# A change to a kernel

A Trainium2 kernel in raw Bass. Each change is traced through the code before it is run; then its result is given, and at the end why.

## The inputs

From the reference program:

~~~python
D_MODEL = 1024
BATCH = 1
SEQ = 512
DEPTH = 2
CHUNK = 64
N_MIXERS = 2
N_CONV_LAYERS = (DEPTH + 1) // 2
N_SSD_LAYERS = DEPTH // 2
N_MOD = 6
EPS = 1e-6
SC_WIDTH = 3
M_EXPAND = 2
M_D_INNER = M_EXPAND * D_MODEL
M_HEAD_DIM = 64
M_N_HEADS = M_D_INNER // M_HEAD_DIM
M_N_GROUPS = 8
M_HEADS_PER_GROUP = M_N_HEADS // M_N_GROUPS
M_D_STATE = 128
M_CONV_WIDTH = 4
M_CONV_DIM = M_D_INNER + 2 * M_N_GROUPS * M_D_STATE
M_IN_DIM = M_D_INNER + M_CONV_DIM + M_N_HEADS
SSD_CHUNK = CHUNK
D_FF = -(-8 * D_MODEL // (3 * 256)) * 256
DEPTH_2 = 1
PLE_DIM = 256
GM_WIDTH = 512
GM_GROUPS = 8
GM_CHUNK = 128
HG_HEADS = 4
HG_KEY = 128
HG_VAL = 128
HG_CHUNK = 64
HG_KW = HG_HEADS * HG_KEY
HG_VW = HG_HEADS * HG_VAL
IN_SPLITS = [GM_WIDTH, GM_WIDTH, HG_KW, HG_KW, HG_VW, HG_VW, D_MODEL, D_MODEL]
IN_COLS = sum(IN_SPLITS)
N_GROUPS = 4
EXP_PER_GROUP = 8
N_EXPERTS = N_GROUPS * EXP_PER_GROUP
TOP_K = 2
D_EXPERT = 512
MOE_BLOCK = 128
_drawn_inputs = setup_inputs
def setup_inputs(seed=0):
    out = dict(first_inputs(seed))
    for name, value in second_inputs(seed + 1).items():
        if name != "x":
            out[name + "_2"] = value
    return out
def setup_inputs(seed=0):
    import zlib
    import numpy as np
    out = dict(_drawn_inputs(seed))
    spreads = {}
    factors = {'m_conv_b': 3.434,
     'm_norm_g': 93.281,
     'gm_ln_g_2': 37.984,
     'gm_ln_b_2': 63.894,
     'hg_lb_param_2': 8.0,
     'hg_norm_g_2': 3.04,
     'g_ple_2': 20.112,
     'gm_b_sp_2': 3.502}
    for name, (base, spread) in spreads.items():
        noise = np.random.default_rng([zlib.crc32(name.encode()), seed]).standard_normal(out[name].shape)
        drawn = base * np.exp(spread * noise) if base else spread * noise
        out[name] = __import__('jax').numpy.asarray(drawn.astype(out[name].dtype))
    for name, factor in factors.items():
        out[name] = (out[name] * factor).astype(out[name].dtype)
    return out
~~~

## The kernel

This version passes the check below. Parts that the changes do not touch are left out, as marked.

~~~python
from contextlib import ExitStack
import concourse.bass as bass
from concourse import mybir
F32 = mybir.dt.float32
F32R = mybir.dt.float32r
BF16 = mybir.dt.bfloat16
I32 = mybir.dt.int32
ALU = mybir.AluOpType
ACT = mybir.ActivationFunctionType
AX = mybir.AxisListType.X
P = 128
T = 512
TT = T // P
D = 1024
DT = D // P
FF = 2816
FT = FF // P
INNER = 2048
SG = 8
SH = 32
SC = T // P
GW = 512
HC = 64
NE = 32
DE = 512
BK = 64
OVB = 15
NB = NE + OVB
EPS = 1e-6
BIG = 1e30
KB = 1024
class Stream:
    def __init__(self, eng, own):
        self.eng, self.own, self.count, self.last = eng, own, {}, None
    def send(self, ins, sem=None):
        if isinstance(sem, tuple):
            ins.then_inc(sem[0], 1)
            self.last = sem
            return
        sem = self.own if sem is None else sem
        ins.then_inc(sem, 1)
        self.count[id(sem)] = self.count.get(id(sem), 0) + 1
        self.last = (sem, self.count[id(sem)])
    def settle(self):
        if self.last:
            self.eng.wait_ge(*self.last)
    def link(self, ins, sem=None):
        self.send(ins, sem)
        self.settle()
def bc(ap, shape):
    return ap.broadcast_to(shape)
def plan():
    groups, ring = [], []
    def grp(kind, j, w, c, nk, k0=0, c2=None, **kw):
        ring.append(("grp", len(groups)))
        groups.append(dict(kind=kind, j=j, w=w, c=c, nk=nk, k0=k0, c2=c2, **kw))
    ada = iter(range(48))
    def ada_next(n=1):
        for _ in range(n):
            u = next(ada, None)
            if u is not None:
                ring.append(("ada", u))
# ... lines 63 to 73 left out
    def ffn(i):
        for half, (p0, p1) in enumerate(((0, 6), (6, 11))):
            for j in range(p0, p1):
                grp("ffn_g", j - p0, f"f_w_in{i}", 256 * j, 8)
                ada_next()
                grp("ffn_u", j - p0, f"f_w_in{i}", FF + 256 * j, 8)
                ada_next()
            for j in range(4):
                grp(("y_first", "y_last")[half], j, f"f_w_out{i}", 256 * j, 2 * (p1 - p0), 2 * p0, src="mid")
                ada_next()
# ... lines 84 to 101 left out
    for j in range(2):
        grp("hg_f", j, "w_in_2", 3 * GW + 256 * j, 8)
        grp("hg_q", j, "w_in_2", 2 * GW + 256 * j, 8)
        if j == 0:
            for jj in range(2):
                grp("hg_og", jj, "w_in_2", 5 * GW + 256 * jj, 8)
    for j in range(4):
        grp("gate_a", j, "w_in_2", 6 * GW + 256 * j, 8)
# ... lines 110 to 134 left out
C_MCONV, C_ADAB, C_MCONVB = 0, 128, 224
C_NG, C_ACONV, C_MNG, C_GMIX, C_GFFN, C_COND = 256, 320, 344, 360, 368, 376
C_LB, C_HGN, C_GPLE, C_GFIN, C_END = 384, 392, 396, 404, 412
def build(nc, I, out, last_group=None, probe=None):
# ... lines 139 to 145 left out
    NG = len(groups)
# ... lines 147 to 149 left out
    W = {"a_w_in": I["a_w_in"][0], "a_w_out": I["a_w_out"][0], "m_w_in": I["m_w_in"][0], "m_w_out": I["m_w_out"][0],
# ... lines 151 to 153 left out
    with ExitStack() as ctx:
        base = (nc.sbuf_base + 31) // 32 * 32
        ctx.enter_context(nc.sbuf_tensor("arena", [P, (nc.sbuf_usable_end - base) // 4 - 16], F32))
        def at(name, kb, shape, dt=F32):
            return nc.alloc_sbuf_tensor_at(name, shape, dt, offset=base + int(kb * KB))
# ... lines 159 to 188 left out
        S = at("S", 189, [P, 3, 256])
# ... lines 190 to 210 left out
        HS = at("HS", 104, [P, 7, P])
# ... lines 212 to 243 left out
        pt_lo = at("pt_lo", 92, [P, 2, T], F32R)
        otok = at("otok", 64, [P, 4, D])
        off = [201.0]
        def const(name, shape, dt=F32):
            n = 2 if dt == BF16 else 4
            for k in shape[1:]:
                n *= k
            t = at(name, off[0], shape, dt)
            off[0] += (n + 31) // 32 * 32 / KB
            return t
        ident = const("ident", [P, P])
        ones = const("ones", [P, P])
        tri = const("tri", [P, P])
        stri = const("stri", [P, P])
        identb = const("identb", [P, P], BF16)
        negb = const("negb", [P, P], BF16)
        cols = const("cols", [P, C_END])
        mod = const("mod", [P, 96])
        sco = const("sco", [P, 4, DT])
        gco = const("gco", [P, 4, DT])
        wdt = const("wdt", [P, DT, SH])
        dtb = const("dtb", [P, SH])
        ahead = const("ahead", [P, SH])
        dsk = const("dsk", [P, 16])
        epsc = const("epsc", [P, 1])
        zero = const("zero", [P, 1])
        sil = const("sil", [P, DT])
        assert base + off[0] * KB <= nc.sbuf_usable_end, off
        stage = at("stage", 178, [P, 4, P])
        pj = ctx.enter_context(nc.psum_tensor("pj", [P, 4, T], F32))
        M = ctx.enter_context(nc.psum_tensor("M", [P, 4, T], F32))
        Mf = M[:, :, :].rearrange("p a b -> p (a b)")
        at_rt = [0]
        def table(shape, dt=F32):
            n = 1
            for k in shape[1:]:
                n *= k
            v = rt[:, at_rt[0]:at_rt[0] + n]
            at_rt[0] += (n + 7) // 8 * 8
            v = v.bitcast(dt) if dt != F32 else v
            names = "abc"[:len(shape) - 1]
            if len(shape) > 2:
                v = v.rearrange("p (" + " ".join(names) + ") -> p " + " ".join(names),
                                **dict(zip(names, shape[1:])))
            return v
        L = table([P, TT, 36])
        io32 = table([P, NE])
        iot = table([P, NE], I32)
        tokid = table([P, TT], I32)
        gmx, gse, gpg, gix = (table([P, TT]) for _ in range(4))
        t4 = table([P, TT, 4])
        ghot = table([P, TT, 4])
        sel, sel2, t8 = (table([P, TT, 8]) for _ in range(3))
        mx = table([P, 2, TT])
        eix = table([P, 2, TT])
# ... lines 299 to 312 left out
        ic = table([P, 2], I32)
        zt = table([P, 32], I32)
        hdram = nc.dram_tensor("h_rows", (T, D), F32).ap()
        ydram = nc.dram_tensor("y_rows", (NB * BK, D), F32).ap()
        idram = nc.dram_tensor("slot_token", (BK * NB, 1), I32).ap()
        sems = {}
        def s(name):
            if name not in sems:
                sems[name] = ctx.enter_context(nc.semaphore(name))
            return sems[name]
        HSTEP = {0: 0, 1: 1, 2: 2, 3: 3, 4: 4, 6: 5}
# ... lines 324 to 378 left out
        def read_out(g):
            return s(f"pj_free{g % 2}"), g // 2 + 1
        def pj2(g):
            return pj[:, 2 * (g % 2):2 * (g % 2) + 2, :]
        def pjt(g):
            return pj2(g).rearrange("p a (b n) -> p (a b) n", n=256)
        block = ctx.enter_context(nc.Block())
        @block.sync
        def _(sp):
# ... lines 388 to 404 left out
            def load_unit(n):
# ... lines 406 to 416 left out
                G = groups[g]
# ... lines 418 to 427 left out
            for n in range(n_moe):
                load_unit(n)
                if n == 10:
# ... lines 431 to 434 left out
                    for hf in range(2):
                        sp.dma_start(dsk[64 * hf:64 * hf + 64, :], I["m_d"][0].rearrange(
                            "(i h) -> h i", h=2)[hf].partition_broadcast(64),
                                     allow_slow_non_contiguous=True).then_inc(s("ssd_in"), 16)
            if moe:
                sp.wait_ge(s("subs_done"), groups[first["pg"] - 1]["end"])
                sp.dma_start(wr[:, :, 0:4], I["w_grp_2"][0].rearrange("(k p) n -> p k n", p=P)).then_inc(s("wr_in"), 16)
                sp.dma_start(wr[:, :, 4:36], I["w_exp_2"][0].rearrange("(k p) n -> p k n", p=P)).then_inc(s("wr_in"), 16)
                def load_expert(e, b):
                    for v in range(6):
                        w = (I["w1_2"], I["w3_2"], I["w2_2"])[v // 2][0]
                        w = w[bass.ds(e, 1)].rearrange("a k n -> (a k) n")
                        if v < 4:
                            src = w[:, 256 * (v % 2):256 * (v % 2) + 256].rearrange("(k p) n -> p k n", p=P)
                            dst = eraw[:, 6 * b + v, :].rearrange("p (k n) -> p k n", n=256)
                        else:
                            src = w[:, 512 * (v % 2):512 * (v % 2) + 512].rearrange("(k p) n -> p k n", p=P)
                            dst = eraw[:, 6 * b + v, :].rearrange("p (k n) -> p k n", n=512)
                        yield v, dst, src
# ... lines 454 to 461 left out
                sp.wait_ge(s("table_ready"), 1)
                nov = sp.value_load(ovt[0:1, OVB:OVB + 1], min_val=0, max_val=OVB)
                with sp.Fori(0, OVB) as j:
                    with sp.If(j < nov):
                        sp.wait_ge(s("e2_used"), NE + j)
                        e = sp.value_load(ovt[0:1, bass.ds(j, 1)], min_val=0, max_val=NE - 1)
                        for v, dst, src in load_expert(e, 0):
                            sp.dma_start(dst, src).then_inc(s("ov_in"), 16)
# ... lines 470 to 483 left out
        def _(pool):
            V = Stream(pool, s("pool"))
            g = nc.gpsimd
            V.send(g.memset(ident[:, :], 0.0))
            V.send(g.memset(identb[:, :], 0.0))
            V.send(g.memset(ones[:, :], 1.0))
            V.send(g.memset(tri[:, :], 1.0))
            V.send(g.memset(stri[:, :], 1.0))
            V.send(g.memset(negb[:, :], 0.0))
            V.send(g.memset(epsc[:, :], EPS))
            V.link(g.memset(zero[:, :], 0.0))
            for m_, cmp, fill, b0 in ((ident, ALU.not_equal, 1.0, 0), (identb, ALU.not_equal, 1.0, 0),
                                      (tri, ALU.is_ge, 0.0, 0), (stri, ALU.is_gt, 0.0, 0), (negb, ALU.is_ge, -BIG, 0)):
# ... lines 497 to 499 left out
                else:
                    V.send(g.affine_select(out=m_[:, :], in_=m_[:, :], compare_op=cmp, fill=fill, base=b0,
                                           pattern=[[1, P]], channel_multiplier=-1))
            V.link(g.memset(zero[:, :], 0.0), s("const_ready"))
            if moe:
                V.link(g.memset(zrow[:, :], 0.0))
# ... lines 506 to 543 left out
            V.send(g.iota(tokid, pattern=[[P, TT]], base=0, channel_multiplier=1))
            V.link(g.memset(zt, 0))
            V.link(g.tensor_copy(io32, iot), s("iota_ready"))
            pool.dma_start(idram.rearrange("(a b) o -> a (b o)", b=32), zt[0:BK * NB // 32, :]).then_inc(
                s("table_clear"), 16)
            pool.wait_ge(s("table_clear"), 16)
            pool.wait_ge(s("slots_ready"), 1)
            for k in range(2):
                for t in range(TT):
                    g.indirect_dma_start(out=idram, out_offset=bass.IndirectOffsetOnAxis(ap=slot_t[:, k, t:t + 1], axis=0),
                                         in_=tokid[:, t:t + 1], in_offset=None).then_inc(s("scattered"), 16)
            pool.wait_ge(s("scattered"), 16 * 2 * TT)
            pool.dma_start(idx[0:BK, :], idram.rearrange("(s b) o -> s (b o)", b=NB)).then_inc(s("idx_in"), 16)
            pool.wait_ge(s("idx_in"), 16)
            pool.wait_ge(s("hrow_out0"), 32)
            pool.wait_ge(s("hrow_out1"), 32)
            def gather(e, b, sem):
                V.link(g.tensor_copy(ic[0:BK, b:b + 1], idx[0:BK, bass.ds(e, 1)]))
                g.indirect_dma_start(out=xg[:, b, :], out_offset=None, in_=hdram,
                                     in_offset=bass.IndirectOffsetOnAxis(ap=ic[0:BK, b:b + 1], axis=0)).then_inc(sem, 16)
            for b in range(2):
                gather(b, b, s(f"xg_in{b}"))
            with pool.Fori(1, NE // 2) as it:
                for b in range(2):
                    e = 2 * it + b
                    pool.wait_ge(s("e_turned"), e - 1)
                    g.tensor_copy(ic[0:BK, b:b + 1], idx[0:BK, bass.ds(e, 1)]).then_inc(s("ic_ready"), 1)
                    pool.wait_ge(s("ic_ready"), e - 1)
                    g.indirect_dma_start(out=xg[:, b, :], out_offset=None, in_=hdram, in_offset=bass.IndirectOffsetOnAxis(
                        ap=ic[0:BK, b:b + 1], axis=0)).then_inc(s(f"xg_in{b}"), 16)
            pool.wait_ge(s("table_ready"), 1)
            nov = pool.value_load(ovt[0:1, OVB:OVB + 1], min_val=0, max_val=OVB)
            with pool.Fori(0, OVB) as j:
                with pool.If(j < nov):
                    pool.wait_ge(s("e_turned"), NE + j)
                    g.tensor_copy(ic[0:BK, 0:1], idx[0:BK, bass.ds(NE + j, 1)]).then_inc(s("ic_ready"), 1)
                    pool.wait_ge(s("ic_ready"), NE - 1 + j)
                    g.indirect_dma_start(out=xg[:, 0, :], out_offset=None, in_=hdram, in_offset=bass.IndirectOffsetOnAxis(
                        ap=ic[0:BK, 0:1], axis=0)).then_inc(s("ov_xg"), 16)
            pool.wait_ge(s("rows_done"), 1)
            for t in range(TT):
                if t >= 2:
                    pool.wait_ge(s("combined"), t - 1)
                for k in range(2):
                    g.indirect_dma_start(out=yg[:, t % 2, k, :], out_offset=None, in_=ydram,
                                         in_offset=bass.IndirectOffsetOnAxis(ap=slot_y[:, k, t:t + 1], axis=0)
                                         ).then_inc(s(f"yg_in{t % 2}"), 16)
        @block.scalar
        def _(act):
            V = Stream(act, s("act"))
            A = nc.scalar.activation
            at_unit = [0]
            at_sub = [0]
            def advance(upto):
                upto = min(upto, len(groups) - 1) if phase[0] else min(upto, n_pre - 1)
                while at_unit[0] < len(units):
                    what, g, s0, s1 = units[at_unit[0]]
                    if what == "grp" and g > upto:
                        return
                    n = at_unit[0]
                    at_unit[0] += 1
                    if what == "ada":
                        continue
                    act.wait_ge(s(f"raw_in{n % 3}"), raw_at[n])
                    for a in range(s0, s1, 4):
# ... lines 609 to 614 left out
            def rsqrt(out_, in_, scale, sem):
                V.link(A(out_, in_, ACT.Ln, bias=epsc[:, 0:1], scale=scale))
                V.send(A(out_, out_, ACT.Exp, scale=-0.5), sem)
# ... lines 618 to 641 left out
            def mid_high(G, g, src, dst):
                nonlocal n_mhi
                act.wait_ge(*read_out(g))
                V.send(A(dst, src, ACT.Copy), s("mid_hi_ready"))
            def ssd_head():
                act.wait_ge(s("ssd_in"), 80)
                V.send(A(ahead[:, :], ahead[:, :], ACT.Exp), s("aexp_ready"))
                act.wait_ge(s("sp_ready"), 1)
                V.send(A(sp[:, 1, :], sp[:, 1, :], ACT.Exp, scale=-1.0), s("spe_ready"))
                act.wait_ge(s("cs_ready"), 1)
                csf = M[:, 1, 0:P]
                V.link(A(ctot[:, :, :], M[:, 1, P:2 * P].rearrange("p (c h) -> p c h", h=SH), ACT.Exp))
                V.send(A(ncs[:, :, :], csf.rearrange("p (c h) -> p c h", h=SH), ACT.Copy, scale=-1.0), s("ncs_ready"))
                act.wait_ge(s("dtex_ready"), 1)
                V.send(A(dte[:, :, :], dte[:, :, :], ACT.Exp), s("dte_ready"))
            def ssd_a(n):
                act.wait_ge(s("ssd_turned"), n + 1)
                V.send(A(btok[:, :, :], M[:, 2, :].rearrange("p (c n) -> p c n", n=P), ACT.Copy), s("bt_ready"))
                V.send(A(cbt[:, :, :], M[:, 3, :].rearrange("p (c n) -> p c n", n=P), ACT.Copy), s("bt_ready"))
            def ssd_exp(n, c):
                act.wait_ge(s("csb_ready"), 4 * n + c + 1)
                for r in range(4):
                    h = 4 * n + r
                    V.send(A(dec[:, c % 2, r, :], M[:, c % 2, P * r:P * r + P], ACT.Exp, bias=ncs[:, c, h:h + 1]),
                           s("dec_ready"))
            def ssd_silu(n, buf, c0, c1, k):
                act.wait_ge(s("conv_ready"), 2 * n + k + 1)
                for i, c in enumerate((c0, c1)):
                    V.send(A(buf[:, i, :], buf[:, i, :], ACT.Silu, bias=cols[:, C_MCONVB + c:C_MCONVB + c + 1]),
                           s("xbc_ready"))
            def ssd_ecs(n):
                act.wait_ge(s("ecs_ready"), n + 1)
                V.send(A(yy[:, :, :], M[:, 0:2, :], ACT.Exp), s("yy_ready"))
            def ssd_norm(n):
                act.wait_ge(s("yg_ready"), n + 1)
                V.send(A(sz[:, :, :], yy[:, :, :], ACT.Square), s("ygsq_ready"))
                act.wait_ge(s("yg_summed"), n + 1)
                rsqrt(rstd[:, :], M[:, 2, :], 1.0 / 256, s("yg_rstd"))
            def ssd_high(n):
                act.wait_ge(s("yn_ready"), n + 1)
                V.send(A(mid_hi[:, 2 * (n % 4):2 * (n % 4) + 2, :], yy[:, :, :], ACT.Copy), s("mid_hi_ready"))
            def hg_chain(jp):
                act.wait_ge(s("hf_f"), jp + 1)
                V.send(A(fk[:, :, :], fk[:, :, :], ACT.Ln), s("lnf_ready"))
                act.wait_ge(s("bcum_ready"), jp + 1)
                V.send(A(fk[:, :, :], bcum[:, :, :], ACT.Exp), s("eb_ready"))
                act.wait_ge(s("qd_ready"), jp + 1)
                V.send(A(fk[:, :, :], bcum[:, :, :], ACT.Exp, scale=-1.0), s("enb_ready"))
                V.send(A(dlast[:, :, :], bcum[:, :, :].rearrange("p a (c t) -> p a c t", t=HC)[:, :, :, HC - 1], ACT.Exp),
                       s("dlast_ready"))
                act.wait_ge(s("kx_ready"), jp + 1)
                V.send(A(kx[:, :, :], kx[:, :, :], ACT.Exp), s("kxe_ready"))
            def hg_k1(n):
                act.wait_ge(s("hg_scores"), n + 1)
                V.send(A(ketok[:, :, :], M[:, 1, :].rearrange("p (b k) -> p b k", k=P), ACT.Copy), s("ketok_ready"))
            def hg_k3(n):
                act.wait_ge(s("hg_out"), n + 1)
                V.send(A(hsq[:, :], M[:, 0, :], ACT.Square), s("osq_ready"))
                act.wait_ge(s("osum_ready"), n + 1)
                rsqrt(rstd[:, :], M[:, 1, :], 1.0 / P, s("orstd_ready"))
                act.wait_ge(s("on_ready"), n + 1)
                V.send(A(yb_hi[:, n, :], o_n[:, n, :], ACT.Copy), s("yb_hi_ready"))
            def expert(b, n, xsem, ov):
                act.wait_ge(s("e_turned"), n + 1)
                A(xgT[:, b, :, :], M[:, b, :].rearrange("p (k t) -> p k t", t=BK), ACT.Copy).then_inc(s("e_xT"), 1)
                act.wait_ge(s("e13_used"), n + 1)
                A(esg[:, b, :], M[:, 2 + b, 0:4 * BK], ACT.Silu).then_inc(s("e_sg"), 1)
            def expert_rows(b, n, row, store_sem, stored):
                act.wait_ge(s("e_rows"), n + 1)
                if stored is not None:
                    act.wait_ge(store_sem, stored)
                A(ytok[:, b, :], pj[0:BK, 2:4, :].rearrange("p a b -> p (a b)"), ACT.Copy).then_inc(s("e_ytok"), 1)
                act.wait_ge(s("e_ytok"), n + 1)
                act.dma_start(ydram[row, :], ytok[:, b, :]).then_inc(store_sem, 16)
            def act_moe():
                for t in range(TT):
                    if t >= 2:
                        act.wait_ge(s(f"hrow_out{t % 2}"), 16)
                    act.wait_ge(s("h_turned"), t + 1)
                    V.link(A(htok[:, t % 2, :], pj[:, 2 * (t % 2):2 * (t % 2) + 2, :].rearrange("p a b -> p (a b)"),
                             ACT.Copy), s("htok_ready"))
                    act.dma_start(hdram[P * t:P * t + P, :], htok[:, t % 2, :]).then_inc(s(f"hrow_out{t % 2}"), 16)
                act.wait_ge(s("r_shift"), 1)
                V.send(A(t4, t4, ACT.Exp), s("r_exp"))
                act.wait_ge(s("r_shift"), 2)
                V.send(A(wex, wex, ACT.Exp), s("r_exp"))
                act.wait_ge(s("hrow_out0"), 32)
                act.wait_ge(s("hrow_out1"), 32)
                def pair(e0, peeled):
                    expert(0, e0, None, False)
                    expert(1, e0 + 1, None, False)
                    for b in range(2):
                        expert_rows(b, e0 + b, slice(BK * b, BK * b + BK) if peeled else
                                    bass.ds((e0 + b) * BK, BK), s(f"y_out{b}"), None if peeled else 8 * e0)
                pair(0, True)
                with act.Fori(1, NE // 2) as it:
                    pair(2 * it, False)
                for b in range(2):
                    act.wait_ge(s(f"y_out{b}"), 16 * NE // 2)
                act.wait_ge(s("table_ready"), 1)
                nov = act.value_load(ovt[0:1, OVB:OVB + 1], min_val=0, max_val=OVB)
                with act.Fori(0, OVB) as jj:
                    with act.If(jj < nov):
                        n = NE + jj
                        expert(0, n, None, True)
                        expert_rows(0, n, bass.ds(n * BK, BK), s("ov_out"), None)
                        act.wait_ge(s("ov_out"), 16 * jj + 16)
                V.link(A(esg[:, 0, 0:1], zero[:, 0:1], ACT.Copy), s("rows_done"))
                act.wait_ge(s("pT_ready"), 1)
                V.send(A(pt_hi[:, :, :], pT[:, :, :], ACT.Copy), s("pt_hi_ready"))
            for g, G in enumerate(groups):
                k, j = G["kind"], G["j"]
                done = (s("subs_done"), G["end"])
                banks = pj2(g)
                free = read_out(g)
                if k == "conv_c":
                    if j:
                        act.wait_ge(*read_out(g - 2))
                    act.wait_ge(*done)
                    V.send(A(cgate[:, :, :], banks, ACT.Copy), free)
                elif k == "conv_b":
                    mid_high(G, g, cu[:, :, :], mid_hi[:, 2 * j:2 * j + 2, :])
                elif k in ("y_only", "y_last"):
                    if j:
                        act.wait_ge(s("ssq_ready"), n_ysq // 4 * 3 + j)
                    act.wait_ge(*read_out(g))
                    V.send(A(sqt[:, :, :], y[:, 2 * j:2 * j + 2, :], ACT.Square), s("ysq_ready"))
                    n_ysq += 1
                elif k == "y_first":
                    act.wait_ge(*done)
                    V.send(A(y[:, 2 * j:2 * j + 2, :], banks, ACT.Copy), free)
                elif k == "ffn_g":
                    if j:
                        act.wait_ge(*read_out(g - 1))
# ... lines 776 to 886 left out
            if moe:
                step(7)
                for t in range(1, TT, 2):
                    act.wait_ge(s("o_turned"), t + 1)
                    V.send(A(otok[:, t, :], pj[:, 2:4, :].rearrange("p a b -> p (a b)"), ACT.Copy), s("otok_odd"))
            else:
                V.settle()
                V.send(A(stage[:, 0, 0:1], zero[:, :], ACT.Copy), s("test_done"))
        @block.vector
        def _(dve):
            V = Stream(dve, s("dve"))
            v = nc.vector
            TS, TN, STT = v.tensor_scalar, v.tensor_tensor, v.scalar_tensor_tensor
# ... lines 900 to 928 left out
            def coefficients(c):
                r, gate_part = c // 2, c % 2
                c0, n = 24 * r + 16 * gate_part, 8 if gate_part else 16
                dve.wait_ge(s("ada_summed"), (12 * r + 12) if gate_part else (12 * r + 8))
                V.link(TN(mod[:, c0:c0 + n], M[:, c % 3, c0:c0 + n], cols[:, C_ADAB + c0:C_ADAB + c0 + n], ALU.add),
                       s("coef_read"))
                ng = C_NG + 8 * (4 * (r // 2) + 2 * (r % 2))
                if gate_part:
                    V.link(TN(gco[:, r, :], mod[:, c0:c0 + 8], cols[:, ng + 8:ng + 16], ALU.mult))
                else:
                    V.link(STT(sco[:, r, :], mod[:, c0 + 8:c0 + 16], 1.0, cols[:, ng:ng + 8], ALU.add, ALU.mult))
# ... lines 940 to 955 left out
                def low(p):
                    for i in (2 * p, 2 * p + 1):
                        dve.wait_ge(s("h_hi_ready"), 8 * HSTEP[r] + i + 1)
                        V.send(TN(h_lo[:, i, :], y[:, i, :], h_hi[:, i, :].bitcast(F32), ALU.subtract), s("h_ready"))
# ... lines 960 to 971 left out
            def mid_low(src, dst, hi):
                n_mid[0] += 1
                dve.wait_ge(s("mid_hi_ready"), n_mid[0])
                V.send(TN(dst, src, hi.bitcast(F32), ALU.subtract), s("mid_ready"))
# ... lines 976 to 986 left out
            def conv4(n, k, dst):
                c0 = (2 * n, 2 * n + 1) if k == 0 else (16 + n, 24 + n)
                w = lambda tap, i: cols[:, C_MCONV + 32 * tap + c0[i]:C_MCONV + 32 * tap + c0[i] + 1]
                V.settle()
                for i in range(2):
                    V.send(TS(dst[:, i, :], pre[:, i, 0:T], w(0, i), None, ALU.mult))
                V.settle()
                for tap in (1, 2, 3):
                    for i in range(2):
                        V.send(STT(dst[:, i, :], pre[:, i, tap:tap + T], w(tap, i), dst[:, i, :], ALU.mult, ALU.add),
                               s("conv_ready") if (tap, i) == (3, 1) else None)
                    V.settle()
# ... lines 999 to 1028 left out
            def heads4(a):
                return a.rearrange("p c (r n) -> p c r n", n=64)
# ... lines 1031 to 1043 left out
            def ssd_scan(n):
                dve.wait_ge(s("ssd_states"), n + 1)
                V.settle()
                r4 = lambda a: a.rearrange("p (r n) -> p r n", n=64)
                V.link(v.tensor_copy(S[:, 0, :], M[:, 2, 0:256]))
                for c in (1, 2):
                    V.link(TN(r4(S[:, c, :]), r4(S[:, c - 1, :]),
                              ctot[:, c, 4 * n:4 * n + 4].unsqueeze(2).broadcast_to((P, 4, 64)), ALU.mult))
                    V.link(TN(S[:, c, :], S[:, c, :], M[:, 2, 256:512] if c == 1 else M[:, 3, 0:256], ALU.add),
                           s("S_ready") if c == 2 else None)
            def ssd_m(n, c):
                dve.wait_ge(s("dec_ready"), 16 * n + 4 * c + 4)
                V.send(TN(dec[:, c % 2, :, :], dec[:, c % 2, :, :],
                          cbt[:, c, :].unsqueeze(1).broadcast_to((P, 4, P)), ALU.mult), s("m_ready"))
            def ssd_y(n):
                dve.wait_ge(s("yy_ready"), n + 1)
                dve.wait_ge(s("ssd_yoff"), n + 1)
                V.settle()
                V.link(TN(yy[:, :, P:], yy[:, :, P:], M[:, 0:2, P:], ALU.mult))
                V.link(TN(yy[:, :, P:], yy[:, :, P:], M[:, 2:4, P:], ALU.add))
                V.link(v.tensor_copy(yy[:, :, 0:P], M[:, 2:4, 0:P]), s("y_banks_read"))
                for i in range(2):
                    V.send(STT(yy[:, i, :], xs[n % 2][:, i, :], dsk[:, 2 * n + i:2 * n + i + 1], yy[:, i, :],
                               ALU.mult, ALU.add))
                V.settle()
                V.link(TN(yy[:, :, :], yy[:, :, :], sz[:, :, :], ALU.mult), s("yg_ready"))
            def ssd_final(n):
                dve.wait_ge(s("yg_rstd"), n + 1)
                V.settle()
                V.link(TN(yy[:, :, :], yy[:, :, :], rstd[:, :].unsqueeze(1).broadcast_to((P, 2, T)), ALU.mult))
                for i in range(2):
                    V.send(TS(yy[:, i, :], yy[:, i, :], cols[:, C_MNG + 2 * n + i:C_MNG + 2 * n + i + 1], None, ALU.mult),
                           s("yn_ready") if i else None)
                p = 2 * (n % 4)
                mid_low(yy[:, :, :], mid_lo[:, p:p + 2, :], mid_hi[:, p:p + 2, :])
# ... lines 1079 to 1105 left out
            def gmlp_out():
                dve.wait_ge(s("gm_mixed"), 1)
                V.settle()
                for i in range(4):
                    V.link(TN(hsq[:, :].rearrange("p (c t) -> p c t", t=P), M[:, i, :].rearrange("p (c t) -> p c t", t=P),
                              bsp[:, i, :].unsqueeze(1).broadcast_to((P, TT, P)), ALU.add))
                    V.link(TN(uact[:, i, :], hsq[:, :], uact[:, i, :], ALU.mult), s("gm_y") if i % 2 else None)
                for p in range(2):
                    dve.wait_ge(s("ya_hi_ready"), p + 1)
                    V.send(TN(ya_lo[:, 2 * p:2 * p + 2, :], uact[:, 2 * p:2 * p + 2, :],
                              ya_hi[:, 2 * p:2 * p + 2, :].bitcast(F32), ALU.subtract), s("ya_ready"))
            def hg_f(jp, g):
                dve.wait_ge(*read_out(g))
                V.settle()
                for i in range(2):
                    h = 2 * jp + i
                    V.send(TS(fk[:, i, :], fk[:, i, :], lbt[:, 1, h:h + 1], lbt[:, 0, h:h + 1], ALU.mult, ALU.add))
                V.settle()
                V.link(TS(ke[:, :, :], fk[:, :, :], -1.0, 1.0, ALU.mult, ALU.add), s("hf_f"))
# ... lines 1125 to 1166 left out
            def expert(b, n):
                dve.wait_ge(s("e13_used"), n + 1)
                dve.wait_ge(s("e_sg"), n + 1)
                TN(eact[:, b, :, :].rearrange("p a t -> p (a t)"), esg[:, b, :], M[:, 2 + b, 4 * BK:8 * BK],
                   ALU.mult).then_inc(s("e_act"), 1)
            def expert_out(b, n):
                dve.wait_ge(s("e2_used"), n + 1)
                v.tensor_copy(eys[:, b, :, :], pj[:, b, :].rearrange("p (k t) -> p k t", t=BK)).then_inc(s("e_ys"), 1)
            def one_hot_first(dst, src, mxv, n, ix, io):
                b3 = lambda a: a.unsqueeze(2).broadcast_to((P, TT, n))
                i3 = io[:, 0:n].unsqueeze(1).broadcast_to((P, TT, n))
                V.link(TN(dst, src, b3(mxv), ALU.is_lt))
                V.link(STT(dst, dst, BIG, i3, ALU.mult, ALU.add))
                V.link(v.tensor_reduce(ix, dst, AX, ALU.min))
                V.link(TN(dst, i3, b3(ix), ALU.is_equal))
# ... lines 1182 to 1250 left out
                def pair(e0):
                    for b in range(2):
                        expert(b, e0 + b)
                        expert_out(b, e0 + b)
# ... lines 1255 to 1407 left out
        def _(pe):
            mm, turn = nc.tensor.matmul, nc.tensor.transpose
            def ada_sum(u):
                c = chunk_of(u)
                pe.wait_ge(s("ada_acc"), u + 1)
                if u % 12 in (0, 8) and c >= 3:
                    pe.wait_ge(s("coef_read"), c - 2)
                for m in range(2):
                    ins = mm(M[:, c % 3, 2 * u + m:2 * u + m + 1], acc[:, u % 2, P * m:P * m + P], ones[:, 0:1],
                             start=True, stop=True)
                ins.then_inc(s("ada_summed"), 1)
            def step(r):
                if 1 <= r <= 4:
# ... lines 1421 to 1425 left out
                    for i, a in enumerate((ssq[:, :], sqt[:, 0, :], sqt[:, 1, :])):
                        ins = mm(M[:, 3, :], ones[:, :], a, start=i == 0, stop=i == 2)
                    ins.then_inc(s("ysum_ready"), 1)
                    pe.wait_ge(s("rstd_y_ready"), r)
# ... lines 1430 to 1433 left out
                for i in range(DT):
                    pe.wait_ge(s("sq_ready"), 8 * r + i + 1)
                    ins = mm(M[:, 3, :], ones[:, :], y[:, i, :], start=i == 0, stop=i == DT - 1)
                ins.then_inc(s("xsum_ready"), 1)
            def products(g, G, k, q, k0, part, last):
                hi, lo = srcs[G.get("src", "h")]
                for m in range(2):
                    cols_ = slice(P * m, P * m + P)
                    o = pj[:, 2 * (g % 2) + m, :]
                    wh, wl = w_hi[:, q % 4, k - k0, cols_], w_lo[:, q % 4, k - k0, cols_]
                    mm(o, wh, hi[:, k, :], start=k == 0, stop=False)
                    mm(o, wh, lo[:, k, :], start=False, stop=False)
                    ins = mm(o, wl, hi[:, k, :], start=False, stop=k == G["nk"] - 1)
                if last:
                    ins.then_inc(s("subs_done"), 1)
            def token_products(g, G):
# ... lines 1450 to 1452 left out
                for t in range(TT):
                    o = pj[:, 2 * (g % 2) + t // 2, 256 * (t % 2):256 * (t % 2) + 256]
                    for q, k0, k1 in G["subs"]:
                        for k in range(k0, k1):
# ... lines 1457 to 1463 left out
            def ssd_head():
# ... lines 1465 to 1475 left out
                dAf = dA[:, :, :].rearrange("p c h -> p (c h)")
                mm(M[:, 1, 0:P], tri[:, :], dAf, start=True, stop=True)
                mm(M[:, 1, P:2 * P], ones[:, :], dAf, start=True, stop=True).then_inc(s("cs_ready"), 1)
            def ssd_a(n):
                pe.wait_ge(s("xbc_ready"), 4 * n + 4)
# ... lines 1481 to 1490 left out
                for c in range(SC):
                    ins = mm(M[:, 3, P * c:P * c + P], bct[n % 2][:, 0, P * c:P * c + P],
                             bct[n % 2][:, 1, P * c:P * c + P], start=True, stop=True)
                ins.then_inc(s("ssd_turned"), 1)
            def ssd_csb(n, c):
                if c < 2:
                    pe.wait_ge(s("xdt_ready"), n + 1)
                else:
                    pe.wait_ge(s("dec_ready"), 16 * n + 4 * (c - 2) + 4)
                for r in range(4):
                    o = M[:, c % 2, P * r:P * r + P]
                    h = 4 * n + r
                    mm(o, bc(dA[:, c, h:h + 1], (P, P)), tri[:, :], start=True, stop=False)
                    ins = mm(o, identb[:, :], negb[:, :], start=False, stop=True)
                ins.then_inc(s("csb_ready"), 1)
            def ssd_states(n):
                pe.wait_ge(s("bt_ready"), 2 * n + 2)
                pe.wait_ge(s("xdt_ready"), n + 1)
                for c in range(3):
                    o = M[:, 2, 256 * c:256 * c + 256] if c < 2 else M[:, 3, 0:256]
                    ins = mm(o, btok[:, c, :], xdte[:, c, :], start=True, stop=True)
                ins.then_inc(s("ssd_states"), 1)
            def ssd_ydiag(n, c):
                pe.wait_ge(s("m_ready"), 4 * n + c + 1)
                pe.wait_ge(s("S_ready"), n + 1)
                for i in range(2):
                    for hf in range(2):
                        ins = mm(M[64 * hf:64 * hf + 64, 2 + i, P * c:P * c + P],
                                 xdt[:, c, P * i + 64 * hf:P * i + 64 * hf + 64], dec[:, c % 2, 2 * i + hf, :],
                                 start=True, stop=True)
            def ssd_ecs(n):
                pe.wait_ge(s("dec_ready"), 16 * n + 16)
                for i in range(2):
                    for c in range(SC):
                        for hf in range(2):
                            h = 4 * n + 2 * i + hf
                            ins = mm(M[64 * hf:64 * hf + 64, i, P * c:P * c + P], bc(dA[:, c, h:h + 1], (P, 64)),
                                     tri[:, :], start=True, stop=True)
                ins.then_inc(s("ecs_ready"), 1)
            def ssd_yoff(n):
                pe.wait_ge(s("yy_ready"), n + 1)
                for i in range(2):
                    for c in range(1, SC):
                        ins = mm(M[:, i, P * c:P * c + P], S[:, c - 1, P * i:P * i + P],
                                 bct[n % 2][:, 1, P * c:P * c + P], start=True, stop=True)
                ins.then_inc(s("ssd_yoff"), 1)
            def ssd_ynorm(n):
                pe.wait_ge(s("ygsq_ready"), n + 1)
                mm(M[:, 2, :], ones[:, :], sz[:, 0, :], start=True, stop=False)
                mm(M[:, 2, :], ones[:, :], sz[:, 1, :], start=False, stop=True).then_inc(s("yg_summed"), 1)
            def turn_wsp():
                pe.wait_ge(s("gm_in"), 80)
                for i in range(GW // 64):
                    ins = turn(Mf[:, P * i:P * i + P], wsp[:, i, :], ident[:, :])
                ins.then_inc(s("wsp_turned"), 1)
            def gm_mix():
                pe.wait_ge(s("gm_ready"), 1)
                for i in range(4):
                    for c in range(TT):
                        for hf in range(2):
                            w = 2 * i + hf
                            ins = mm(M[64 * hf:64 * hf + 64, i, P * c:P * c + P], vn[:, c, 64 * w:64 * w + 64],
                                     wspT[:, w, :], start=True, stop=True)
                ins.then_inc(s("gm_mixed"), 1)
            def hg_scores(n):
# ... lines 1556 to 1561 left out
                for b in range(TT):
                    mm(M[:, 0, P * b:P * b + P], fk[:, i, P * b:P * b + P], qd[:, i, P * b:P * b + P],
                       start=True, stop=True)
                for b in range(TT):
                    ins = turn(M[:, 1, P * b:P * b + P], ke[:, i, P * b:P * b + P], ident[:, :])
                ins.then_inc(s("hg_scores"), 1)
            def hg_dstate(n):
                pe.wait_ge(s("ketok_ready"), n + 1)
                if n:
                    pe.wait_ge(s("HS_ready"), n)
                for c in range(7):
                    p0 = 64 * (c % 2)
                    ins = mm(M[:, 2 + c % 2, P * (c // 2):P * (c // 2) + P], ketok[p0:p0 + 64, c // 2, :],
                             vtok[p0:p0 + 64, c // 2, P * n:P * n + P], start=True, stop=True)
                ins.then_inc(s("hg_dS"), 1)
            def hg_out(n):
                pe.wait_ge(s("att_ready"), n + 1)
                pe.wait_ge(s("HS_ready"), n + 1)
                for b in range(TT):
                    mm(M[:, 0, P * b:P * b + P], vtok[:, b, P * n:P * n + P], att[:, b, :], start=True, stop=False)
                    for c in (2 * b, 2 * b + 1):
                        if c:
                            ins = mm(M[:, 0, HC * c:HC * c + HC], HS[:, c - 1, :], qd[:, n % 2, HC * c:HC * c + HC],
                                     start=False, stop=c % 2 == 1)
                ins.then_inc(s("hg_out"), 1)
            def hg_norm(n):
                pe.wait_ge(s("osq_ready"), n + 1)
                mm(M[:, 1, :], ones[:, :], hsq[:, :], start=True, stop=True).then_inc(s("osum_ready"), 1)
            def turn_xg(e, b):
                for k in range(DT):
                    ins = turn(M[:, b, BK * k:BK * k + BK], xg[:, b, P * k:P * k + P], ident[0:BK, 0:BK])
                ins.then_inc(s("e_turned"), 1)
            def w13(b):
                for w in range(2):
                    for f in range(4):
                        o = M[:, 2 + b, 256 * w + BK * f:256 * w + BK * f + BK]
                        u = eraw[:, 6 * b + 2 * w + f // 2, :].rearrange("p (k n) -> p k n", n=256)
                        for k in range(DT):
                            ins = mm(o, u[:, k, P * (f % 2):P * (f % 2) + P], xgT[:, b, k, :],
                                     start=k == 0, stop=k == DT - 1)
                ins.then_inc(s("e13_used"), 1)
            def w2(b):
                for d in range(DT):
                    u = eraw[:, 6 * b + 4 + d // 4, :].rearrange("p (k n) -> p k n", n=512)
                    for k in range(4):
                        ins = mm(pj[:, b, BK * d:BK * d + BK], u[:, k, P * (d % 4):P * (d % 4) + P], eact[:, b, k, :],
                                 start=k == 0, stop=k == 3)
                ins.then_inc(s("e2_used"), 1)
            def turn_rows(b):
                rows = pj[0:BK, 2:4, :].rearrange("p a b -> p (a b)")
                for k in range(DT):
                    ins = turn(rows[:, P * k:P * k + P], eys[:, b, k, :], ident[:, :])
                ins.then_inc(s("e_rows"), 1)
            def expert_pair(it, e0, peeled):
                for b in range(2):
                    e = e0 + b
                    pe.wait_ge(s(f"xg_in{b}"), 16 * it + 16)
                    if not peeled:
                        pe.wait_ge(s("e_xT"), e - 1)
                    turn_xg(e, b)
                    pe.wait_ge(s("e_xT"), e + 1)
                    if not peeled:
                        pe.wait_ge(s("e_act"), e - 1)
                    for w in range(2):
                        pe.wait_ge(s(f"e_in{3 * b + w}"), 32 * it + 32)
                    w13(b)
                for b in range(2):
                    e = e0 + b
                    pe.wait_ge(s("e_act"), e + 1)
                    if not peeled:
                        pe.wait_ge(s("e_ys"), e - 1)
                    pe.wait_ge(s(f"e_in{3 * b + 2}"), 32 * it + 32)
                    w2(b)
                for b in range(2):
                    e = e0 + b
                    pe.wait_ge(s("e_ys"), e + 1)
                    if not peeled or b:
                        pe.wait_ge(s("e_ytok"), e)
                    turn_rows(b)
            def moe_program():
# ... lines 1642 to 1650 left out
                for t in range(TT):
                    if t >= 2:
                        pe.wait_ge(s("htok_ready"), t - 1)
                    rows = pj[:, 2 * (t % 2):2 * (t % 2) + 2, :].rearrange("p a b -> p (a b)")
                    for i in range(DT):
                        ins = turn(rows[:, P * i:P * i + P], y[:, i, P * t:P * t + P], ident[:, :])
                    ins.then_inc(s("h_turned"), 1)
                pe.wait_ge(s("chosen"), 1)
                for t in range(TT):
                    o = M[:, 1, NE * t:NE * t + NE]
                    mm(o, stri[:, :], Aall[:, t, :], start=True, stop=t == 0)
                    for u in range(t):
                        mm(o, ones[:, :], Aall[:, u, :], start=False, stop=u == t - 1)
                for t in range(TT):
                    ins = mm(M[:, 2, 0:NE], ones[:, :], Aall[:, t, :], start=t == 0, stop=t == TT - 1)
                ins.then_inc(s("ranks"), 1)
                pe.wait_ge(s("slots_ready"), 1)
                pe.wait_ge(s("htok_ready"), TT)
                expert_pair(0, 0, True)
                with pe.Fori(1, NE // 2) as it:
                    expert_pair(it, 2 * it, False)
                pe.wait_ge(s("table_ready"), 1)
                nov = pe.value_load(ovt[0:1, OVB:OVB + 1], min_val=0, max_val=OVB)
                with pe.Fori(0, OVB) as j:
                    with pe.If(j < nov):
                        e = NE + j
                        pe.wait_ge(s("ov_xg"), 16 * j + 16)
# ... lines 1678 to 1689 left out
                pe.wait_ge(s("rows_done"), 1)
                mm(M[:, 3, 0:1], ones[:, :], ones[:, 0:1], start=True, stop=True).then_inc(s("experts_done"), 1)
                pe.wait_ge(s("p_in"), 16)
                for i in range(2):
# ... lines 1694 to 1696 left out
                for t in range(TT):
                    pe.wait_ge(s("comb_ready"), t + 1)
                    if t >= 2:
                        pe.wait_ge(s("x_new"), 40 + 2 * (t - 1))
                    o = pj[:, 2 * (t % 2):2 * (t % 2) + 2, :].rearrange("p a b -> p (a b)")
                    for i in range(DT):
                        ins = turn(o[:, P * i:P * i + P], yg[:, t % 2, 0, P * i:P * i + P], ident[:, :])
# ... lines 1704 to 1770 left out
            for i in range(DT):
                if i >= 4:
                    pe.wait_ge(s("x_new"), i - 3)
                for t in range(TT):
                    ins = turn(pj[:, i % 4, P * t:P * t + P], xtok[:, t, P * i:P * i + P], ident[:, :])
                ins.then_inc(s("x_turned"), 1)
            pe.wait_ge(s("x_new"), 8)
# ... lines 1778 to 1789 left out
                sem, base = G.get("wait", (None, 0))
# ... lines 1791 to 1828 left out
_INS = ("x", "c", "ada_w", "ada_b", "norm_g", "a_w_in", "a_conv_w", "a_w_out", "m_w_in", "m_conv_w", "m_conv_b",
# ... lines 1830 to 1832 left out
def kernel(**inputs):
# ... lines 1834 to 1839 left out
    for name in _INS:
        a = _np.ascontiguousarray(inputs[name])
        arrays[f"in_{name}_dram"] = a
        args[name] = nc.dram_tensor(f"in_{name}_dram", a.shape, _mybir.dt.from_np(a.dtype), kind="ExternalInput").ap()
    out = nc.dram_tensor("out_0_dram", (1, T, D), F32, kind="ExternalOutput").ap()
# ... lines 1845 to 1848 left out
~~~

## The check

Each version is built for the chip and then run in the instruction-level simulator with its race detector on. The run must end, and the outputs must be finite and agree with the reference within bounds. A version can fail by a data race, a semaphore race, a deadlock, NaN or inf, wrong values, a read of memory that it has not written, or a refusal by the build. The simulator fills memory that was never written with NaN and refuses most reads of bytes that still belong to an earlier tile.

## Change 1, to the kernel above

~~~diff
--- before.py
+++ after.py
@@ -268,6 +268,7 @@
         epsc = const("epsc", [P, 1])
         zero = const("zero", [P, 1])
         sil = const("sil", [P, DT])
+        spare = const("spare", [P, 1])
         assert base + off[0] * KB <= nc.sbuf_usable_end, off
         stage = at("stage", 178, [P, 4, P])
         pj = ctx.enter_context(nc.psum_tensor("pj", [P, 4, T], F32))
@@ -569,6 +570,7 @@
                     pool.wait_ge(s("e_turned"), e - 1)
                     g.tensor_copy(ic[0:BK, b:b + 1], idx[0:BK, bass.ds(e, 1)]).then_inc(s("ic_ready"), 1)
                     pool.wait_ge(s("ic_ready"), e - 1)
+                    g.tensor_tensor(spare[:, :], zero[:, :], zero[:, :], ALU.add)
                     g.indirect_dma_start(out=xg[:, b, :], out_offset=None, in_=hdram, in_offset=bass.IndirectOffsetOnAxis(
                         ap=ic[0:BK, b:b + 1], axis=0)).then_inc(s(f"xg_in{b}"), 16)
             pool.wait_ge(s("table_ready"), 1)
@@ -578,6 +580,7 @@
                     pool.wait_ge(s("e_turned"), NE + j)
                     g.tensor_copy(ic[0:BK, 0:1], idx[0:BK, bass.ds(NE + j, 1)]).then_inc(s("ic_ready"), 1)
                     pool.wait_ge(s("ic_ready"), NE - 1 + j)
+                    g.tensor_tensor(spare[:, :], zero[:, :], zero[:, :], ALU.add)
                     g.indirect_dma_start(out=xg[:, 0, :], out_offset=None, in_=hdram, in_offset=bass.IndirectOffsetOnAxis(
                         ap=ic[0:BK, 0:1], axis=0)).then_inc(s("ov_xg"), 16)
             pool.wait_ge(s("rows_done"), 1)
@@ -744,8 +747,8 @@
                     with act.If(jj < nov):
                         n = NE + jj
                         expert(0, n, None, True)
-                        expert_rows(0, n, bass.ds(n * BK, BK), s("ov_out"), None)
-                        act.wait_ge(s("ov_out"), 16 * jj + 16)
+                        expert_rows(0, n, bass.ds(n * BK, BK), s("ov_out"), 16 * jj)
+                act.wait_ge(s("ov_out"), 16 * nov)
                 V.link(A(esg[:, 0, 0:1], zero[:, 0:1], ACT.Copy), s("rows_done"))
                 act.wait_ge(s("pT_ready"), 1)
                 V.send(A(pt_hi[:, :, :], pT[:, :, :], ACT.Copy), s("pt_hi_ready"))
@@ -1587,7 +1590,10 @@
             def hg_norm(n):
                 pe.wait_ge(s("osq_ready"), n + 1)
                 mm(M[:, 1, :], ones[:, :], hsq[:, :], start=True, stop=True).then_inc(s("osum_ready"), 1)
+            def carry_wait(o):
+                mm(o, ones[:, :], ones[:, 0:1], start=True, stop=True)
             def turn_xg(e, b):
+                carry_wait(M[:, b, 0:1])
                 for k in range(DT):
                     ins = turn(M[:, b, BK * k:BK * k + BK], xg[:, b, P * k:P * k + P], ident[0:BK, 0:BK])
                 ins.then_inc(s("e_turned"), 1)
@@ -1609,6 +1615,7 @@
                 ins.then_inc(s("e2_used"), 1)
             def turn_rows(b):
                 rows = pj[0:BK, 2:4, :].rearrange("p a b -> p (a b)")
+                carry_wait(pj[:, 2, 0:1])
                 for k in range(DT):
                     ins = turn(rows[:, P * k:P * k + P], eys[:, b, k, :], ident[:, :])
                 ins.then_inc(s("e_rows"), 1)
~~~

### Trace

1. Hunks.
- H1: new SBUF constant `spare` [P,1] fp32.
- H2: GpSimd `tensor_tensor(spare, zero, zero, add)` in the pair loop, after the `ic_ready` wait, before the gather into `xg[:, b]`.
- H3: the same in the overflow loop, before the gather into `xg[:, 0]`.
- H4: ScalarE overflow loop: the trailing `ov_out` wait becomes `stored = 16 * jj`; one `ov_out >= 16 * nov` wait follows the loop.
- H5: `carry_wait` matmul into `M[:, b, 0:1]` at the head of `turn_xg`.
- H6: `carry_wait` into `pj[:, 2, 0:1]` at the head of `turn_rows`.

2. H1. Does it fit? Constants in bytes: four fp32 masks 2048, two bf16 512, `cols` 1648→1664, `mod` 384, `sco`+`gco` 256, `wdt` 1024, `dtb`+`ahead` 256, `dsk` 64, `epsc`/`zero`/`sil` 96: 6304. With `spare`, 6336. 201 KiB + 6336 = 212160. The Trainium skill, "SBUF — State Buffer", gives about 208 KiB usable = 212992, leaving some 830 bytes. The arena ends 64 bytes short of that. It fits.

3. H2, operands. All SBUF, fp32, 128 partitions, legal on GpSimd. `zero` is written by `V.link(g.memset(zero[:, :], 0.0), s("const_ready"))`, which waits for its own completion on this engine. Nothing reads `spare`.

4. H2, is the gather still behind the index copy? The peeled gathers increment `pool`, not `ic_ready`. it=1, b=0: e=2, the copy raises `ic_ready` to 1, wait 1. b=1: 2, wait 2. Last: e=31, 30, wait 30. The wait now stands before the add; the DMA is issued after it, so `ic` is complete.

5. H2, writes of `spare`. The add has no `then_inc`, so no wait names its completion. Sequence: add(e=2), gather DMA, wait `e_turned >= 2`, copy, wait `ic_ready >= 2`, add(e=3). Does the copy's completion cover add(e=2)? The Trainium skill, "GPSIMD Engine Reference", says a Pool instruction completes when all eight cores are done, idle cores included, and each core serves its own 16 partitions and starts the next instruction after finishing its share. The copy for e=3 therefore completes only after every core passed add(e=2), and add(e=3) waits on that copy. Each partition of `spare` is also written by one and the same core each time. The write-after-write is closed by `pool.wait_ge(s("ic_ready"), e - 1)`.

6. H3. j=0: the copy raises `ic_ready` to 31, wait `NE - 1 + 0` = 31; j=14: 45. The same copy-and-wait stands between successive adds, also between add(e=31) and j=0.

7. H4, `ytok[:, 0]` reuse. jj=0: wait `ov_out >= 0`; earlier stores were awaited by `y_out{b} >= 256`. jj=1: wait 16, store 0 has landed before the copy overwrites `ytok`. jj=14: wait 224. Can two stores share the count? Store jj is issued after the wait for 16·jj, so one is in flight at a time, and 16·jj is met only by store jj−1 in full. After the loop `16 * nov` equals the total: nov=0 gives 0, nov=15 gives 240. `rows_done` follows, so the `ydram` gathers stay behind every store. `nov` is loaded before the loop; a register-valued wait has the form of `16 * jj + 16`.

8. H4, what did the removed wait order? Beyond the orders of step 7, only `expert(0, n+1)` behind the store. That writes `xgT` and `esg`, which the store does not touch, and keeps its `e_turned` and `e13_used` waits.

9. H5. Output [128,1] fp32 from `ones` [128,128] and `ones[:, 0:1]`, the form of the `experts_done` matmul. Is bank b free? ScalarE reads `M[:, b]` for e−2 and increments `e_xT` to e−1; `pe.wait_ge(s("e_xT"), e - 1)` precedes the call. Peeled: bank 1 held the ranks, covered by `slots_ready`. The first transpose overwrites column 0 in the same bank. The Trainium skill, "TensorE: Matmul & The Clock Gate", states matmuls start and end in program order. Both start at row 0; the warning for one bank concerns different row tiles. Column 0 is rewritten on all 128 partitions, so 128.0 never reaches `xgT`. The transposes accumulate nothing, so cleared bits cost nothing. The overflow calls lie in lines left out of `moe_program`.

10. H6. The write covers 128 partitions of bank 2, the rows only 0..63. Previous reader of partitions 0..63: the `ytok` copy, covered by `e_ytok >= e`; peeled b=0 by `htok_ready >= TT`. Partitions 64..127 were last read by the `htok` copy, under the same wait. VectorE's `expert_out` reads banks 0 and 1 only. Column 0 on 0..63 is overwritten by k=0; partitions 64..127 are not read by `pj[0:BK, 2:4, :]`, and later transposes rewrite the bank in TensorE order.

11. Weighing. No wait is lost and no value changes. The riskiest new access is the unsignalled repeated write of `spare`, closed by the `ic_ready` wait between any two adds; next come the PE writes of H5 and H6, closed by matmul order. The version is expected to pass.

Verdict before the run: it passes the check (chance of passing: 66 in 100).

### Result

The version passed the check.

## Why change 1 passed

A near version failed with a data race:

~~~text
RaceCondition: Single-core race (core 0)
WRITE(sg_66) without proper synchronization with prior op WRITE(rt_132) which is Pool instruction #177, but this WRITE is only synchronized with Pool instructions through #176.
Prior Instruction I-978 :  PL Memset wait:S[ic_ready]>=R[Pool_tmp_975] out=[dt.int32@rt_132_set+1840:[[5120, 128], [1, 1]]] mode=Const constant=0 
Current Instruction I-2829 : ACT Activation wait:S[subs_done]>=290 out=[dt.float32@sg_66_set:[[1024, 128], [1, 1024]]] in=[dt.float32@pj_set:[[2048, 128], [1, 1024]], 0, 1, 0] func=ActivationFunctionType.Sigmoid  update:S[pj_free0]++1
  Fi
~~~

From that version to this one:

~~~diff
--- before.py
+++ after.py
@@ -269,4 +269,5 @@
         zero = const("zero", [P, 1])
         sil = const("sil", [P, DT])
+        spare = const("spare", [P, 1])
         assert base + off[0] * KB <= nc.sbuf_usable_end, off
         stage = at("stage", 178, [P, 4, P])
@@ -570,5 +571,5 @@
                     g.tensor_copy(ic[0:BK, b:b + 1], idx[0:BK, bass.ds(e, 1)]).then_inc(s("ic_ready"), 1)
                     pool.wait_ge(s("ic_ready"), e - 1)
-                    g.memset(zt[:, 0:1], 0)
+                    g.tensor_tensor(spare[:, :], zero[:, :], zero[:, :], ALU.add)
                     g.indirect_dma_start(out=xg[:, b, :], out_offset=None, in_=hdram, in_offset=bass.IndirectOffsetOnAxis(
                         ap=ic[0:BK, b:b + 1], axis=0)).then_inc(s(f"xg_in{b}"), 16)
@@ -580,5 +581,5 @@
                     g.tensor_copy(ic[0:BK, 0:1], idx[0:BK, bass.ds(NE + j, 1)]).then_inc(s("ic_ready"), 1)
                     pool.wait_ge(s("ic_ready"), NE - 1 + j)
-                    g.memset(zt[:, 0:1], 0)
+                    g.tensor_tensor(spare[:, :], zero[:, :], zero[:, :], ALU.add)
                     g.indirect_dma_start(out=xg[:, 0, :], out_offset=None, in_=hdram, in_offset=bass.IndirectOffsetOnAxis(
                         ap=ic[0:BK, 0:1], axis=0)).then_inc(s("ov_xg"), 16)
~~~

The weakest place is the last filler add on GpSimd. It has no `then_inc`. Each earlier add is covered by the next `tensor_copy(ic…)` and its `ic_ready` wait, but after the last one the Pool program issues only waits and DMAs, with the `value_load` among them when `nov` is 0.

The near version shows the cost. Its filler `g.memset(zt[:, 0:1], 0)` wrote into the `rt` table. The message has a ScalarE Sigmoid writing `sg_66` over `rt_132`, synchronized with Pool only through #176, while the memset is #177. #176 is likely the last index copy and #177 the last filler. The message does not name the loop, and the placements of `rt` and `sg` are left out.

The rule comes from the message: a write must be ordered after the completion of another engine's earlier write to the same bytes, under any tensor name. A DMA issued behind the filler does not carry that completion.

This version holds through `spare = const("spare", [P, 1])`. It takes its own 32-byte slot, 6304 bytes past 201 KiB, which no other printed instruction touches, so the uncovered add has no later access to race with. In the passing kernel `zt` was written only by `V.link(g.memset(zt, 0))`, which waits for its own completion. The pass settles nothing about the chip (not run).

The trace in hindsight. The forecast was right, but the reasons cover only part of the risk. Steps 5 and 6 decided it by ordering add against add through `ic_ready`. They never followed the last add, which no wait covers. Step 3 said "Nothing reads `spare`" but did not ask whether another tensor later writes those bytes, which is where the near version raced.

Steps 9 and 10 rested on left-out lines: the increment of `slots_ready` and the overflow calls in `moe_program`. Step 2 rested on an approximate limit, and step 7 on a guess about the `16 * nov` wait. The result settles both for the build and the simulator.

To carry over. When a change adds an unsignalled filler write on GpSimd, follow its last execution as well as the repeats, and check whether any tensor placed on the same SBUF bytes is accessed later by another engine.
